# A change to a kernel

A Trainium2 kernel in raw Bass. Each change is traced through the code before it is run; then its result is given, and at the end why.

## The inputs

From the reference program:

~~~python
D_MODEL = 1024
BATCH = 1
SEQ = 128
DEPTH = 1
DEC_BATCH = 1
DEC_SEQ = 2048
PAST_LEN = 256
GRID_W = 64
MIX_WIDTH = D_MODEL
POOL_WINDOWS = (2, 4, 8, 16)
POOL_WIDTH = MIX_WIDTH // 4
POOL_GROUP = POOL_WIDTH // len(POOL_WINDOWS)
ATTN_WIDTH = MIX_WIDTH - POOL_WIDTH
N_HEADS = 6
HEAD_DIM = ATTN_WIDTH // (2 * N_HEADS)
V_DIM = 2 * HEAD_DIM
IN_WIDTH = POOL_WIDTH + 3 * ATTN_WIDTH
N_EXPERTS = 16
CAPACITY_FACTOR = 2
D_EXPERT = D_MODEL
ROPE_BASE = 10000.0
EPS = 1e-6
Q_BLOCK = 128
kernel_name = "hybrid_pool_diffattn_ec_moe_diffusion_step"
_drawn_inputs = setup_inputs
def setup_inputs(seed: int = 0) -> dict:
    key = jax.random.key(seed)
    ks = jax.random.split(key, 32)
    f32 = jnp.float32
    nrm = lambda k, shape, s: jax.random.normal(k, shape, f32) * s
    D = D_MODEL
    return {
        "x_prompt": nrm(ks[0], (BATCH, SEQ, D), 1.0),
        "x_sample": nrm(ks[1], (DEC_BATCH, DEC_SEQ, D), 1.0),
        "cache_k": nrm(ks[2], (DEC_BATCH, DEPTH, PAST_LEN, N_HEADS, 2, HEAD_DIM), 1.0),
        "cache_v": nrm(ks[3], (DEC_BATCH, DEPTH, PAST_LEN, N_HEADS, V_DIM), 1.0),
        "c": nrm(ks[4], (DEC_BATCH, D), 1.0),
        "c_ctx": nrm(ks[5], (D,), 1.0),
        "norm1_g": 1.0 + nrm(ks[6], (DEPTH, D), 0.02),
        "norm2_g": 1.0 + nrm(ks[7], (DEPTH, D), 0.02),
        "w_ada": nrm(ks[8], (DEPTH, D, 6 * D), 0.5 * D ** -0.5),
        "b_ada": nrm(ks[9], (DEPTH, 6 * D), 0.02),
        "w_in": nrm(ks[10], (DEPTH, D, IN_WIDTH), D ** -0.5),
        "q_norm_g": 1.0 + nrm(ks[11], (DEPTH, HEAD_DIM), 0.02),
        "k_norm_g": 1.0 + nrm(ks[12], (DEPTH, HEAD_DIM), 0.02),
        "lambda_q1": nrm(ks[13], (DEPTH, HEAD_DIM), 0.1),
        "lambda_k1": nrm(ks[14], (DEPTH, HEAD_DIM), 0.1),
        "lambda_q2": nrm(ks[15], (DEPTH, HEAD_DIM), 0.1),
        "lambda_k2": nrm(ks[16], (DEPTH, HEAD_DIM), 0.1),
        "subln_g": 1.0 + nrm(ks[17], (DEPTH, V_DIM), 0.02),
        "w_pool": nrm(ks[18], (DEPTH, len(POOL_WINDOWS), POOL_GROUP, POOL_GROUP), POOL_GROUP ** -0.5),
        "pool_scale": 1.0 + nrm(ks[19], (DEPTH, POOL_WIDTH), 0.1),
        "w_out": nrm(ks[20], (DEPTH, MIX_WIDTH, D), MIX_WIDTH ** -0.5),
        "w_router": nrm(ks[21], (DEPTH, D, N_EXPERTS), D ** -0.5),
        "w_gate": nrm(ks[22], (DEPTH, N_EXPERTS, D, D_EXPERT), D ** -0.5),
        "w_up": nrm(ks[23], (DEPTH, N_EXPERTS, D, D_EXPERT), D ** -0.5),
        "w_down": nrm(ks[24], (DEPTH, N_EXPERTS, D_EXPERT, D), D_EXPERT ** -0.5),
    }
def setup_inputs(seed=0):
    import zlib
    import numpy as np
    out = dict(_drawn_inputs(seed))
    spreads = {}
    factors = {'cache_k': 6.348,
     'cache_v': 5.296,
     'norm1_g': 2.875,
     'norm2_g': 8.0,
     'q_norm_g': 8.0,
     'k_norm_g': 3.16,
     'lambda_q1': 8.0,
     'lambda_k1': 8.0,
     'lambda_q2': 8.0,
     'lambda_k2': 8.0,
     'subln_g': 8.0,
     'pool_scale': 4.328}
    for name, (base, spread) in spreads.items():
        noise = np.random.default_rng([zlib.crc32(name.encode()), seed]).standard_normal(out[name].shape)
        drawn = base * np.exp(spread * noise) if base else spread * noise
        out[name] = __import__('jax').numpy.asarray(drawn.astype(out[name].dtype))
    for name, factor in factors.items():
        out[name] = (out[name] * factor).astype(out[name].dtype)
    return out
~~~

## The kernel

This version passes the check below. Parts that the changes do not touch are left out, as marked.

~~~python
from contextlib import ExitStack
import numpy as np
import concourse.bass as bass
from concourse import mybir
F32 = mybir.dt.float32
F32R = mybir.dt.float32r
BF16 = mybir.dt.bfloat16
U32 = mybir.dt.uint32
ALU = mybir.AluOpType
ACT = mybir.ActivationFunctionType
AX = mybir.AxisListType.X
P = 128
D = 1024
KD = D // P
T = 2048
TP = 128
NS = T // P
NT = NS + 1
PAST = 256
NPAST = PAST // P
H = 6
# ... lines 22 to 24 left out
KEYS = PAST + T
GRID_W = 64
EPS = 1e-6
LAMBDA_INIT = 0.2
NE = 16
CAP = 2 * T // NE
CAPP = 2 * TP // NE
SLOTS = CAPP + CAP
# ... lines 33 to 42 left out
def stage_condition(nc, g, io):
# ... lines 44 to 47 left out
    with ExitStack() as ctx:
        def sb(name, shape, dt=F32):
            return ctx.enter_context(nc.sbuf_tensor(name, shape, dt))
# ... lines 51 to 69 left out
        ps_t = ctx.enter_context(nc.psum_tensor("a_ps_t", [P, 4, 512], F32))
        ps_p = ctx.enter_context(nc.psum_tensor("a_ps_p", [P, 2, 512], F32))
        ps_m = ctx.enter_context(nc.psum_tensor("a_ps_m", [P, 512], F32))
        ps_ab = ctx.enter_context(nc.psum_tensor("a_ps_ab", [P, 512], F32))
# ... lines 74 to 141 left out
        def _(act):
# ... lines 143 to 154 left out
            nc.scalar.copy(wp[:, 0], wp_raw[:]).then_inc(wp_hi, 1)
            for q, (n0, nt) in enumerate(GROUPS):
# ... lines 157 to 165 left out
                for fc in range(2):
# ... lines 167 to 169 left out
                    nc.scalar.copy(dst, ps_p[:, fc, 0:nt * P]).then_inc(p_done, 1)
        @block.vector
        def _(dve):
            dve.wait_ge(c_in, 32)
            nc.vector.tensor_copy(cT[:], c_raw[:].rearrange("p b k -> p k b")).then_inc(c_packed, 1)
            def mod_rows(s):
# ... lines 176 to 178 left out
                nc.vector.tensor_tensor(mod[:, 512 * s:512 * s + 512], ps_m[0:2, :], mod[:, 512 * s:512 * s + 512],
                                        ALU.add).then_inc(mod_done, 1)
            def means(q):
                n0, nt = GROUPS[q]
                dve.wait_ge(ss_done, n0 + nt)
                nc.vector.tensor_scalar(ms[:, n0:n0 + nt], ss[:, n0:n0 + nt], 1.0 / D, EPS, ALU.mult,
                                        ALU.add).then_inc(ms_done, 1)
            def scale_x(q):
                n0, nt = GROUPS[q]
                dve.wait_ge(rinv_done, q + 1)
                for n in range(n0, n0 + nt):
                    nc.vector.tensor_scalar(xt[:, n % 8, :], xt[:, n % 8, :], rinv[:, n:n + 1], None,
                                            ALU.mult).then_inc(xn_done, 1)
# ... lines 192 to 199 left out
            nc.vector.scalar_tensor_tensor(g1row[:], mod[:, D:2 * D], 1.0, g1row[:], ALU.add,
                                           ALU.mult).then_inc(a1_done, 1)
# ... lines 202 to 206 left out
            for q, (n0, nt) in enumerate(GROUPS):
# ... lines 208 to 214 left out
                for k in range(KD):
# ... lines 216 to 218 left out
                    nc.vector.tensor_scalar(h32[:, k % 2, 0:w], ps_t[:, k % 4, 0:w], ab[:, 0, k, b:b + 1],
                                            ab[:, 1, k, b:b + 1], ALU.mult, ALU.add).then_inc(h32_done, 1)
# ... lines 221 to 230 left out
        def _(pe):
            def ada(s):
# ... lines 233 to 235 left out
                for k in range(KD):
                    mm = nc.tensor.matmul(ps_m[0:2, :], scT[:, k, :], slab[:, s % 2, k, :], start=(k == 0),
                                          stop=(k == KD - 1))
                mm.then_inc(slab_used, 1)
# ... lines 240 to 244 left out
            for v, rows in enumerate((g1row, mod)):
                for k in range(KD):
                    o = 2 * (KD * v + k)
                    mm = nc.tensor.matmul(ps_ab[:, o:o + 2], rows[:, k * P:k * P + P], g.ident[0:2, 0:2],
                                          start=True, stop=True)
            mm.then_inc(ab_ready, 1)
            for q, (n0, nt) in enumerate(GROUPS):
                w = nt * P
                pe.wait_ge(xn_done, n0 + nt)
                for k in range(KD):
                    if KD * q + k >= 4:
                        pe.wait_ge(h32_done, KD * q + k - 3)
                    for j in range(nt):
                        mm = nc.tensor.transpose(ps_t[:, k % 4, j * P:j * P + P],
                                                 xt[:, (n0 + j) % 8, k * P:k * P + P], g.ident[:])
                    mm.then_inc(xT_ready, 1)
# ... lines 261 to 265 left out
                for fc in range(2):
                    if q:
                        pe.wait_ge(p_done, 2 * (q - 1) + fc + 1)
                    for k in range(KD):
                        for a, b in ((0, 0), (0, 1), (1, 0)):
                            mm = nc.tensor.matmul(ps_p[:, fc, 0:w], wp[:, a, k, fc * P:fc * P + P],
                                                  hg[:, q % 2, 0:nt, b, k, :], start=(k == 0 and a + b == 0),
                                                  stop=(k == KD - 1 and a == 1))
                    mm.then_inc(p_ready, 1)
                if q < 4:
                    ada(FIRST + 2 * q + 1)
def stage_pool(nc, g, io):
# ... lines 278 to 280 left out
    with ExitStack() as ctx:
        def sb(name, shape, dt=F32):
            return ctx.enter_context(nc.sbuf_tensor(name, shape, dt))
# ... lines 284 to 293 left out
        cat = sb("cat_p", [P, 2, 4, 2, P], F32R)
# ... lines 295 to 301 left out
        cat_saved = [sem("p_cat_saved0"), sem("p_cat_saved1")]
# ... lines 303 to 309 left out
        def _(sp):
# ... lines 311 to 325 left out
            for n, (q, fc) in enumerate(JOBS):
                sp.wait_ge(cat_lo, n + 1)
                nt = 4 if q < 4 else 1
                sp.dma_start(g.cat[4 * q:4 * q + nt, :, fc].rearrange("t p l c -> p t l c"),
                             cat[:, n % 2, 0:nt].bitcast(F32)).then_inc(cat_saved[n % 2], 16)
# ... lines 331 to 336 left out
        def _(dve):
# ... lines 338 to 343 left out
            for src, out, n in ((g.pT, pooled, T), (g.pTp, pooled_p, TP)):
                e = n + 2 * PAD
                for fc in range(2):
# ... lines 347 to 352 left out
                    else:
                        linked(nc.vector.tensor_tensor(sums[:, 1, 2:e - 1], sums[:, 0, 1:e - 2], sums[:, 0, 3:e],
                                                       ALU.add))
                        linked(nc.vector.tensor_tensor(sums[:, 2, 4:e - 3], sums[:, 1, 2:e - 5], sums[:, 1, 6:e - 1],
                                                       ALU.add))
                        linked(nc.vector.tensor_tensor(sums[64:P, 0, 8:e - 8], sums[64:P, 2, 4:e - 12],
                                                       sums[64:P, 2, 12:e - 4], ALU.add))
                        ends = ((0, 2), (64, 0))
                    for r, s in ends:
                        for side, at in ((0, PAD), (1, e - 2 * PAD)):
                            linked(nc.vector.tensor_tensor(sums[r:r + 64, s, at:at + PAD],
                                                           sums[r:r + 64, s, at:at + PAD],
                                                           edge[r:r + 64, fc, side, :], ALU.mult))
                        ins = nc.vector.scalar_tensor_tensor(out[r:r + 64, fc, :], sums[r:r + 64, s, PAD:PAD + n],
                                                             inv_w[r:r + 64, fc:fc + 1], x[r:r + 64, PAD:PAD + n],
                                                             ALU.mult, ALU.subtract)
                        ins.then_inc(pooled_done, 1)
                    dve.wait_ge(pooled_done, 2 * (fc + 1) + (4 if n == TP else 0))
            for n, (q, fc) in enumerate(JOBS):
                nt = 4 if q < 4 else 1
                dve.wait_ge(cat_hi, n + 1)
                nc.vector.scalar_tensor_tensor(cat[:, n % 2, 0:nt, 1, :],
                                               ps[:, n % 4, 0:nt * P].rearrange("p (t c) -> p t c", c=P),
                                               pscale[:, fc:fc + 1], cat[:, n % 2, 0:nt, 0, :].bitcast(F32),
                                               ALU.mult, ALU.subtract).then_inc(cat_lo, 1)
            dve.wait_ge(trig_in, 16 * 7)
            for v in range(2):
                for j in range(4):
                    nc.vector.tensor_tensor(tabs[:, :, v, j, :], trig[:, v],
                                            gains[:, v, j // 2:j // 2 + 1, :].broadcast_to([P, NT, HD]),
                                            ALU.mult).then_inc(tabs_done, 1)
        @block.scalar
        def _(act):
            act.wait_ge(small_in, 48)
            for n, (q, fc) in enumerate(JOBS):
                nt = 4 if q < 4 else 1
                act.wait_ge(mm_done, n + 1)
                if n >= 2:
                    act.wait_ge(cat_saved[n % 2], 16 * (n // 2))
                nc.scalar.activation(cat[:, n % 2, 0:nt, 0, :], ps[:, n % 4, 0:nt * P].rearrange("p (t c) -> p t c", c=P),
                                     ACT.Copy, scale=pscale[:, fc:fc + 1]).then_inc(cat_hi, 1)
# ... lines 394 to 403 left out
class Slot:
    def __init__(self, h, i, j=None, odd=0, first=None):
# ... lines 406 to 408 left out
        self.par = ref % 2
        self.prev_par = 1 - self.par if ref else 0
        self.zero = j is None and i == 0
        self.front, self.back, self.qkv, self.kq = kinds(h, ref)
def kinds(h, i):
    front = None if h < 1 or h > H else ("prompt" if i == NS else "sample")
    if i:
        back = None if h < 1 or h > H else "sample"
    else:
        back = "prompt" if h >= 2 else None
    return front, back, h < H, (h < H if i else 1 <= h <= H)
def all_steps():
    return [(h, i) for h in range(H + 1) for i in range(NT)] + [(H + 1, 0)]
class Event:
    def __init__(self, sem, per, par=None, sync=None):
        self.sem, self.par, self.sync = sem, par, sync
# ... lines 425 to 439 left out
    def wait(self, eng, s, k=0):
        value = self.before(s) + k
        if isinstance(value, int):
            if value > 0:
                eng.wait_ge(self.sem, value)
        else:
            assert self.start[(s.h, s.first)] + (self.per[(s.h, s.first)] if s.odd else 0) + k > 0
            eng.wait_ge(self.sem, value)
            if self.sync and eng is self.sync[0]:
                eng.sem_inc(self.sync[1], 1)
def run_steps(eng, h, body):
    first = 3 if h <= 1 else 1
    for i in range(first):
        body(Slot(h, i))
    with eng.Fori(0, (NS - 1 - first) // 2) as j:
        for odd in range(2):
            body(Slot(h, None, j, odd, first))
    for i in range(NS - 1, NT):
        body(Slot(h, i))
def stage_heads(nc, g, io, outs):
    GROUPS = ((0, 1024), (1024, 2048), (2048, KEYS))
    BLOCKS = KEYS // P
# ... lines 462 to 467 stand in the diff
            return ctx.enter_context(nc.sbuf_tensor(name, shape, dt))
        def sem(name):
            sems.append(ctx.enter_context(nc.semaphore(name)))
            return sems[-1]
        sync_passed = sem("sync_passed")
        def event(name, per, par=None):
            return Event(sem(name), per, par, (nc.sync, sync_passed))
        kT = sb("kT", [P, 2, 2, KEYS], F32R)
        kTp = sb("kTp", [P, 2, 2, P], F32R)
        v = sb("v", [P, 2, BLOCKS, P])
        vp = sb("vp", [P, 2, P])
# ... lines 479 to 491 left out
        qT_out = sb("qT_out", [P, 2, 4 * P], F32R)
        qT = sb("qT", [P, 2, 4 * P], F32R)
        qTp = sb("qTp", [P, 2, 4 * P], F32R)
# ... lines 495 to 499 left out
        on = sb("on", [P, P])
        cat = sb("cat_h", [P, 2, 2, P], F32R)
# ... lines 502 to 512 left out
        oss = sb("oss", [P, 1])
        oms = sb("oms", [P, 1])
        orr = sb("orr", [P, 1])
# ... lines 516 to 521 left out
        sg = sb("sg", [P, 1])
        ps_s = ctx.enter_context(nc.psum_tensor("ps_s", [P, 5 * 512], F32))
        ps_t = ctx.enter_context(nc.psum_tensor("ps_t", [P, 2, 512], F32))
        ps_m = ctx.enter_context(nc.psum_tensor("ps_m", [P, 512], F32))
        qT_dram = nc.dram_tensor("qT_d", (2, NS, P, 4 * P), F32).ap()
        def on_front(n_s, n_p):
            return lambda h, i, front, back, qkv, kq: {"sample": n_s, "prompt": n_p, None: 0}[front]
        def on_back(n_s, n_p):
            return lambda h, i, front, back, qkv, kq: {"sample": n_s, "prompt": n_p, None: 0}[back]
        def on_qkv(n):
            return lambda h, i, front, back, qkv, kq: n if qkv else 0
        def on_kq(n):
            return lambda h, i, front, back, qkv, kq: n if kq else 0
# ... lines 535 to 540 left out
        aT_act, aT_dve = event("aT_act", on_back(ACT_COPIES, 1)), event("aT_dve", on_back(5 - ACT_COPIES, 0))
        o_done, o_sq_done, oms_done, orr_done, on_done, oT_ready, o_hi, o_lo = (
            event(n, on_back(1, 1)) for n in ("o_done", "o_sq_done", "oms_done", "orr_done", "on_done", "oT_ready", "o_hi", "o_lo"))
        cat_saved = [event(f"cat_saved{q}", on_back(16, 16), q) for q in range(2)]
        qkv_ready, qk_copied, v_copied = (event(n, on_qkv(1)) for n in ("qkv_ready", "qk_copied", "v_copied"))
        hT_in = [event(f"hT_in{q}", on_qkv(16), q) for q in range(2)]
# ... lines 547 to 549 left out
        sin_done, hi_done, kq_ready, kq_copied = (event(n, on_kq(2)) for n in ("sin_done", "qk_hi", "kq_ready", "kq_copied"))
        qT_saved = [event(f"qT_saved{q}", lambda h, i, f, b, qkv, kq: 16 if kq and i else 0, q) for q in range(2)]
        qT_in = [event(f"qT_in{q}", on_front(16, 0), q) for q in range(2)]
        w_in, w_hi, w_lo = sem("w_in_h"), sem("w_hi"), sem("w_lo")
        past_in, past_hi, past_lo, past_ready, past_copied, ctx_saved = (
            sem(n) for n in ("past_in", "past_hi", "past_lo", "past_ready", "past_copied", "ctx_saved"))
# ... lines 556 to 558 left out
        def groups_of(kind):
            return GROUPS if kind == "sample" else ((0, P),)
        @block.sync
        def _(sp):
            def loads(t, prior):
                if t.qkv:
                    if prior is not None:
                        qkv_ready.wait(sp, prior, 1 if t.zero else 0)
                    sp.dma_start(hT[:, t.par].bitcast(F32).rearrange("p l k c -> p (l k c)"),
                                 g.hT[bass.ds(t.i, 1)].rearrange("o p c -> (o p) c")).then_inc(hT_in[t.par].sem, 16)
                if t.front == "sample":
                    if prior is not None:
                        s_ready.wait(sp, prior, 0)
                    if t.j is None and t.i < 2:
                        saver = Slot(t.h - 1, t.i + 1)
                        qT_saved[saver.par].wait(sp, saver, 16)
                    else:
                        for q in range(2):
                            sp.wait_ge(qT_saved[q].sem, qT_saved[q].start[(t.h, 0)])
# ... lines 578 to 580 left out
                if t.qkv:
                    if prior is not None:
                        if t.zero:
                            return
                        cos_done.wait(sp, prior, 1 if prior.kq else 0)
                        sin_done.wait(sp, prior, 2 if prior.kq else 0)
                    load_tab(t)
            def load_tab(t):
                sp.dma_start(tab[:, t.par].rearrange("p v j c -> p (v j c)"),
                             g.tabs[:, bass.ds(t.i, 1)].rearrange("p o c -> p (o c)")).then_inc(tab_in[t.par].sem, 16)
            def load_weights(h):
                if h:
                    sp.wait_ge(w_hi, h)
                    sp.wait_ge(w_lo, h)
# ... lines 595 to 614 left out
            def body(s):
                if s.zero and s.h < H:
# ... lines 617 to 622 left out
                if s.zero and s.h + 1 < H:
                    load_weights(s.h + 1)
                if s.zero and s.kq:
# ... lines 626 to 628 left out
                    v_copied.wait(sp, s)
                    sp.dma_start(outs["ctx_v"][0, 0, :, s.h - 1], vp[:, (s.h - 1) % 2]).then_inc(ctx_saved, 16)
                    if s.h < H:
                        load_tab(s)
                if s.kq and not s.zero:
                    kq_copied.wait(sp, s, 1)
                    sp.dma_start(qT_dram[s.h % 2, bass.ds(s.i - 1, 1)].rearrange("o p c -> (o p) c"),
                                 qT_out[:, s.par].bitcast(F32)).then_inc(qT_saved[s.par].sem, 16)
                if s.back:
                    o_lo.wait(sp, s, 1)
                    tile, head = (NS, s.h - 2) if s.zero else (s.i - 1, s.h - 1)
                    sp.dma_start(g.cat[bass.ds(tile, 1), :, 2 + head].rearrange("o p l c -> (o p) l c"),
                                 cat[:, s.par].bitcast(F32)).then_inc(cat_saved[s.par].sem, 16)
            for h in range(H + 1):
                run_steps(sp, h, body)
            s = Slot(H + 1, 0)
            o_lo.wait(sp, s, 1)
            sp.dma_start(g.cat[NS, :, 2 + H - 1], cat[:, 0].bitcast(F32)).then_inc(cat_saved[0].sem, 16)
            for ev in cat_saved + qT_saved:
                sp.wait_ge(ev.sem, ev.total)
            sp.wait_ge(ctx_saved, 32 * H)
        @block.tensor
        def _(pe):
            def scores(s, c):
                head = s.h - 1
                if c == 0:
                    if s.front == "sample":
                        qT_in[s.par].wait(pe, s, 16)
                    else:
                        kq_copied.wait(pe, s)
                    if s.zero:
                        kq_copied.wait(pe, s)
                        pe.wait_ge(past_copied, s.h)
                for n, (lo, hi) in enumerate(groups_of(s.front)):
                    if c == 1 and s.front == "sample":
                        exp_done.wait(pe, s, n + 1)
                    elif s.front == "sample" and not s.zero:
# ... lines 666 to 668 left out
                    stationary = qT[:, s.par] if s.front == "sample" else qTp[:, head % 2]
                    at = lo if s.front == "sample" else 1024 * c
                    for half in range(2):
                        lhs = stationary[:, (2 * c + half) * P:(2 * c + half + 1) * P]
                        for x in range(lo, hi, 512):
                            y = min(x + 512, hi)
                            keys = kT[:, head % 2, c, x:y] if s.front == "sample" else kTp[:, head % 2, c, :]
                            mm = nc.tensor.matmul(ps_s[:, at + x - lo:at + y - lo], lhs, keys, start=(half == 0),
                                                  stop=(half == 1))
                    mm.then_inc(s_ready.sem, 1)
            def turn(s, n):
                blocks = TGROUPS[n] if s.back == "sample" else [0]
                src = e[:, s.prev_par, 0] if s.back == "sample" else ep[:, 0]
                mixed.wait(pe, s, n + 1)
                if n == 0:
# ... lines 684 to 692 stand in the diff
                mm.then_inc(aT_ready.sem, 1)
            def weighted(s, n):
                head = s.h - 1 if s.back == "sample" else s.h - 2
                blocks = TGROUPS[n] if s.back == "sample" else [0]
                if n < ACT_COPIES:
                    aT_act.wait(pe, s, n + 1)
                else:
                    aT_dve.wait(pe, s, n - ACT_COPIES + 1)
                if n == 0:
                    qk_copied.wait(pe, s)
                    v_copied.wait(pe, s)
                    o_done.wait(pe, s)
                for m, b in enumerate(blocks):
                    vals = v[:, head % 2, b, :] if s.back == "sample" else vp[:, head % 2, :]
                    last = BLOCKS - 1 if s.back == "sample" else 0
                    mm = nc.tensor.matmul(ps_m[:, 0:P], aT[:, n % 2, m * P:m * P + P], vals, start=(b == 0),
                                          stop=(b == last))
                mm.then_inc(pv_part.sem, 1)
            def attention_back(s):
                if s.back == "prompt":
                    turn(s, 0)
                    weighted(s, 0)
                    return
                turn(s, 0)
                turn(s, 1)
                for n in range(5):
# ... lines 719 to 742 stand in the diff
                        mm = nc.tensor.transpose(ps_t[:, 0, (NPAST * c + t) * P:(NPAST * c + t + 1) * P],
                                                 past_parts[:, t, c].rearrange("p l d -> p (l d)"), g.ident[:])
                mm.then_inc(past_ready, 1)
            def turn_kq(s):
# ... lines 747 to 753 stand in the diff
                        mm = nc.tensor.transpose(ps_t[:, 1, (2 * c + half) * P:(2 * c + half + 1) * P],
                                                 parts[:, c, half:half + 2, :].rearrange("p l d -> p (l d)"),
# ... lines 756 to 761 stand in the diff
                for c in range(2):
                    mm = nc.tensor.transpose(ps_t[:, 0, c * P:c * P + P],
                                             parts[:, 2 + c, 0:2, :].rearrange("p l d -> p (l d)"), g.ident[:])
# ... lines 765 to 777 stand in the diff
                if s.back:
                    attention_back(s)
# ... lines 780 to 792 stand in the diff
        @block.scalar
        def _(act):
            def copy_turned(s, n):
                aT_ready.wait(act, s, n + 1)
                pv_part.wait(act, s, max(n - 1, 0))
                w_ = 4 * P if s.back == "sample" else P
                nc.scalar.copy(aT[:, n % 2, 0:w_], ps_t[:, n % 2, 0:w_]).then_inc(aT_act.sem, 1)
            def exps(s, c):
                negm_done.wait(act, s, c + 1)
                aT_ready.wait(act, s, 0)
                coef_done.wait(act, s, 0)
                for n, (lo, hi) in enumerate(groups_of(s.front)):
                    if s.front == "sample":
# ... lines 806 to 808 left out
                    nc.scalar.activation(out, src, ACT.Exp, bias=negm[:, s.par, c:c + 1], scale=HD ** -0.5,
                                         accum_out=acc).then_inc(exp_done.sem, 1)
            def body(s):
                if s.back:
                    for n in range(ACT_COPIES if s.back == "sample" else 1):
                        copy_turned(s, n)
                if s.front:
                    exps(s, 0)
                if s.zero and s.h < H:
                    act.wait_ge(w_in, 48 * (s.h + 1))
                    qkv_ready.wait(act, s)
                    nc.scalar.copy(w[:, 0], w_raw[:].rearrange("p k c n -> p k (c n)")).then_inc(w_hi, 1)
# ... lines 821 to 823 left out
                    nc.scalar.copy(past_parts[:, :, :, 0, :].bitcast(F32R), past[:]).then_inc(past_hi, 1)
                if s.back:
                    o_done.wait(act, s, 1)
                    nc.scalar.activation(o_sq[:], o[:], ACT.Square, accum_out=oss[:]).then_inc(o_sq_done.sem, 1)
                if s.kq:
                    rot_done.wait(act, s, 1)
                    kq_ready.wait(act, s)
                    nc.scalar.copy(parts[:, :, 0, :].bitcast(F32R), rot[:]).then_inc(hi_done.sem, 1)
                    nc.scalar.copy(parts[:, 0:2, 2, :].bitcast(F32R), rot[:, 0:2, :]).then_inc(hi_done.sem, 1)
                if s.front:
                    exps(s, 1)
                if s.qkv:
                    qkv_ready.wait(act, s, 1)
                    if s.kq:
                        qkn_done.wait(act, s, 1)
                    nc.scalar.copy(qk[:].rearrange("p j d -> p (j d)"), ps_m[:, 0:2 * P]).then_inc(qk_copied.sem, 1)
                    if s.j is None and s.i == NS:
                        dst = vp[:, s.h % 2, :]
                        if s.h >= 2:
                            act.wait_ge(ctx_saved, 32 * (s.h - 1))
# ... lines 844 to 864 stand in the diff
            for h in range(H + 1):
                run_steps(act, h, body)
            body(Slot(H + 1, 0))
        @block.gpsimd
        def _(pool):
            def body(s):
                if s.kq:
                    ms_done.wait(pool, s, 1)
                    nc.gpsimd.tensor_tensor(r4[:], ms4[:], g.nhalf[:, 0:4], ALU.pow).then_inc(r4_done.sem, 1)
                    qkn_done.wait(pool, s, 1)
                    tab_in[s.prev_par].wait(pool, s, 0)
                    t = tab[:, s.prev_par]
                    nc.gpsimd.tensor_tensor(cosp[:], qkn[:], t[:, 0], ALU.mult).then_inc(cos_done.sem, 1)
                    def halves(x, b):
                        return x.rearrange("p j (a b c) -> p (j a) b c", a=2, b=2)[:, :, b, :]
                    for b in range(2):
                        nc.gpsimd.tensor_tensor(halves(sinp[:], b), halves(qkn[:], 1 - b), halves(t[:, 1], b),
                                                ALU.mult).then_inc(sin_done.sem, 1)
                    cos_done.wait(pool, s, 1)
                    sin_done.wait(pool, s, 2)
                    hi_done.wait(pool, s)
                    lo_done.wait(pool, s)
# ... lines 887 to 899 stand in the diff
        @block.vector
        def _(dve):
            def coefficient(s):
                exp_done.wait(dve, s)
                sums = l3[:, s.prev_par] if s.back == "sample" else l3p[:, :, 0:1]
                o_done.wait(dve, s)
                nc.vector.tensor_reduce(l[:], sums, AX, ALU.add).then_inc(l_sum.sem, 1)
                l_sum.wait(dve, s, 1)
                nc.vector.reciprocal(rl[:], l[:]).then_inc(l_rec.sem, 1)
                l_rec.wait(dve, s, 1)
                mixed.wait(dve, s)
                nc.vector.scalar_tensor_tensor(coef[:], l[:, 0:1], rl[:, 1:2], neglam[:], ALU.mult,
                                               ALU.mult).then_inc(coef_done.sem, 1)
                coef_done.wait(dve, s, 1)
            def mix(s, n):
                if s.back == "sample":
# ... lines 916 to 919 left out
                nc.vector.scalar_tensor_tensor(a, b, coef[:], a, ALU.mult, ALU.add).then_inc(mixed.sem, 1)
            def maximum(s, c, n):
                lo, hi = groups_of(s.front)[n]
                at = lo if s.front == "sample" else 1024 * c
                per = len(groups_of(s.front))
                s_ready.wait(dve, s, per * c + n + 1)
                nc.vector.tensor_reduce(mx[:, c, n:n + 1], ps_s[:, at:at + hi - lo], AX, ALU.max).then_inc(mx_part.sem, 1)
            def negate(s, c):
                per = len(groups_of(s.front))
# ... lines 929 to 932 left out
                nc.vector.tensor_scalar(negm[:, s.par, c:c + 1], mxc[:, c:c + 1], -HD ** -0.5, None,
                                        ALU.mult).then_inc(negm_done.sem, 1)
            def copy_turned(s, n):
# ... lines 936 to 938 left out
                nc.vector.tensor_copy(aT[:, n % 2, 0:w_], ps_t[:, n % 2, 0:w_]).then_inc(aT_dve.sem, 1)
            def body(s):
                if s.back:
                    coefficient(s)
                    mix(s, 0)
                    if s.back == "sample":
                        mix(s, 1)
                if s.front:
                    maximum(s, 0, 0)
                if s.back == "sample":
                    mix(s, 2)
                if s.front:
                    for n in range(1, len(groups_of(s.front))):
                        maximum(s, 0, n)
                    negate(s, 0)
                if s.back == "sample":
                    mix(s, 3)
                    mix(s, 4)
                if s.kq:
                    qk_copied.wait(dve, s)
                    sq_sum.wait(dve, s)
                    nc.vector.tensor_tensor(qk2[:], qk[:], qk[:], ALU.mult).then_inc(sq_done.sem, 1)
                    sq_done.wait(dve, s, 1)
                    nc.vector.tensor_reduce(sq4[:], qk2[:], AX, ALU.add).then_inc(sq_sum.sem, 1)
                    sq_sum.wait(dve, s, 1)
                    r4_done.wait(dve, s)
                    nc.vector.tensor_scalar(ms4[:], sq4[:], 1.0 / HD, EPS, ALU.mult, ALU.add).then_inc(ms_done.sem, 1)
                if s.back == "sample":
                    for n in range(ACT_COPIES, 5):
                        copy_turned(s, n)
                if s.zero and s.h < H:
                    dve.wait_ge(w_hi, s.h + 1)
                    nc.vector.tensor_tensor(w[:, 1], w_raw[:].rearrange("p k c n -> p k (c n)"),
                                            w[:, 0].bitcast(F32), ALU.subtract).then_inc(w_lo, 1)
                    dve.wait_ge(past_hi, s.h + 1)
                    nc.vector.tensor_tensor(past_parts[:, :, :, 1, :].bitcast(F32R), past[:],
                                            past_parts[:, :, :, 0, :], ALU.subtract).then_inc(past_lo, 1)
                if s.kq:
                    r4_done.wait(dve, s, 1)
                    cos_done.wait(dve, s)
                    sin_done.wait(dve, s)
                    nc.vector.tensor_tensor(qkn[:], qk[:], r4[:].rearrange("p (j o) -> p j o", o=1).broadcast_to([P, 4, HD]),
                                            ALU.mult).then_inc(qkn_done.sem, 1)
                if s.back:
                    pv_part.wait(dve, s, 5 if s.back == "sample" else 1)
                    on_done.wait(dve, s)
# ... lines 985 to 1006 stand in the diff
            pairs = lam_in[:].rearrange("p (a b) d -> p a b d", b=2)
            nc.vector.tensor_tensor(lam_prod[:], pairs[:, :, 0, :], pairs[:, :, 1, :], ALU.mult).then_inc(lam_step, 1)
            dve.wait_ge(lam_step, 1)
            nc.vector.tensor_reduce(lam2[:], lam_prod[:], AX, ALU.add).then_inc(lam_step, 1)
            dve.wait_ge(lam_step, 3)
            nc.vector.tensor_tensor(neglam[:], lam_e[:, 1:2], lam_e[:, 0:1], ALU.subtract).then_inc(lam_step, 1)
            dve.wait_ge(lam_step, 4)
            nc.vector.tensor_scalar(neglam[:], neglam[:], -LAMBDA_INIT, None, ALU.add).then_inc(lam_step, 1)
            nc.vector.tensor_scalar(sg[:], sg_raw[:], 1.0 - LAMBDA_INIT, None, ALU.mult).then_inc(lam_step, 1)
            dve.wait_ge(lam_step, 6)
            for h in range(H + 1):
                run_steps(dve, h, body)
            body(Slot(H + 1, 0))
# ... lines 1020 to 1022 left out
def stage_output(nc, g, io, outs):
    LOOP_FROM, LOOP_PAIRS = 3, 6
    sems = []
    with ExitStack() as ctx:
        def sb(name, shape, dt=F32):
            return ctx.enter_context(nc.sbuf_tensor(name, shape, dt))
# ... lines 1029 to 1035 left out
        cat = sb("cat_o", [P, 2, KD, 2, P], F32R)
# ... lines 1037 to 1050 left out
        ps_y = ctx.enter_context(nc.psum_tensor("ps_y", [P, 2, 2, 512], F32))
        ps_t = ctx.enter_context(nc.psum_tensor("o_ps_t", [P, 2, 512], F32))
        ps_l = ctx.enter_context(nc.psum_tensor("ps_l", [P, 512], F32))
# ... lines 1054 to 1076 left out
        def _(sp):
# ... lines 1078 to 1081 left out
            def tile_of(t):
                return bass.ds(t, 1)
            def load(t, par, prompt, before):
                hold(y_ready, t - 1)
                sp.dma_start(cat[:, par].bitcast(F32).rearrange("p k l c -> p (k l c)"),
                             g.cat[tile_of(t)].rearrange("o p k l c -> (o p) (k l c)")).then_inc(cat_in[par], 16)
# ... lines 1088 to 1122 left out
        def _(pe):
            def turn(t, par):
                wait_positive(pe, h2_done, t + 1)
                wait_positive(pe, h2T_done, 2 * t)
                for half in range(2):
                    for k in range(4 * half, 4 * half + 4):
                        mm = nc.tensor.transpose(ps_t[:, half, (k % 4) * P:(k % 4) * P + P], h2[:, par, k * P:k * P + P],
                                                 g.ident[:])
                    mm.then_inc(h2T_ready, 1)
            def logits(t, par):
# ... lines 1133 to 1135 left out
                for k in range(KD):
                    mm = nc.tensor.matmul(ps_l[:, 0:NE], h2T[:, k, :], w_router[:, k, :], start=(k == 0),
                                          stop=(k == KD - 1))
                mm.then_inc(logits_ready, 1)
            def body(t, par, prompt, before):
# ... lines 1141 to 1146 left out
                for k in range(KD):
                    for a, b in ((0, 0), (0, 1), (1, 0)):
                        for half in range(2):
                            mm = nc.tensor.matmul(ps_y[:, par, half, :], cat[:, par, k, a, :],
# ... lines 1151 to 1154 left out
                mm.then_inc(y_ready, 1)
# ... lines 1156 to 1162 left out
        def _(dve):
# ... lines 1164 to 1168 left out
            for b in range(2):
                nc.vector.scalar_tensor_tensor(rows[:, b, 2, :], rows[:, b, 2, :], 1.0, g2[:], ALU.add,
                                               ALU.mult).then_inc(rows_made, 1)
            dve.wait_ge(rows_made, 2)
            def softmax(t):
# ... lines 1174 to 1177 left out
                nc.vector.tensor_scalar(nmax[:], lmax[:], -1.0, None, ALU.mult).then_inc(nmax_done, 1)
# ... lines 1179 to 1182 left out
                nc.vector.tensor_scalar(dst, lexp[:], lrec[:], None, ALU.mult).then_inc(aff_done, 1)
            def body(t, par, prompt, before):
                wait_positive(dve, x1_saved[par], 16 * before)
                wait_positive(dve, y_ready, t + 1)
                for half in range(2):
                    sl = slice(512 * half, 512 * half + 512)
                    nc.vector.tensor_tensor(x1[:, par, sl], ps_y[:, par, half, :], rows[:, prompt, 0, sl],
                                            ALU.mult).then_inc(gated, 1)
                wait_positive(dve, x_in[par], 16 * before + 16)
                wait_positive(dve, gated, 2 * t + 2)
                nc.vector.tensor_tensor(x1[:, par, :], x1[:, par, :], xt[:, par, :], ALU.add).then_inc(x1_done, 1)
# ... lines 1194 to 1196 left out
                nc.vector.tensor_scalar(ms[:, par:par + 1], ss[:, par:par + 1], 1.0 / D, EPS, ALU.mult,
                                        ALU.add).then_inc(ms_done, 1)
# ... lines 1199 to 1201 left out
                nc.vector.scalar_tensor_tensor(h2[:, par, :], x1[:, par, :], rinv[:, par:par + 1],
                                               rows[:, prompt, 2, :], ALU.mult, ALU.mult).then_inc(scaled, 1)
                wait_positive(dve, scaled, t + 1)
                nc.vector.tensor_tensor(h2[:, par, :], h2[:, par, :], rows[:, prompt, 1, :], ALU.add).then_inc(h2_done, 1)
# ... lines 1206 to 1208 left out
        def _(act):
            for k in range(KD):
                act.wait_ge(wraw_in[k % 2], 16 * (k // 2 + 1))
                nc.scalar.copy(w[:, 0, k, :], w_raw[:, k % 2, :]).then_inc(whi, 1)
# ... lines 1213 to 1216 left out
            def copies(t):
                wait_positive(act, logits_ready, t)
                for half in range(2):
                    wait_positive(act, h2T_ready, 2 * t + half + 1)
                    nc.scalar.copy(h2T[:, 4 * half:4 * half + 4, :],
                                   ps_t[:, half, :].rearrange("p (k c) -> p k c", c=P)).then_inc(h2T_done, 1)
# ... lines 1223 to 1234 left out
        def _(pool):
            def body(t, par, prompt, before):
                wait_positive(pool, ms_done, t + 1)
                wait_positive(pool, scaled, t - 1)
                nc.gpsimd.tensor_tensor(rinv[:, par:par + 1], ms[:, par:par + 1], g.nhalf[:, 0:1],
                                        ALU.pow).then_inc(rinv_done, 1)
            run_tiles(pool, body)
def stage_select(nc, g):
    BITS = 30
    sems = []
    with ExitStack() as ctx:
        def sb(name, shape, dt=F32):
            return ctx.enter_context(nc.sbuf_tensor(name, shape, dt))
# ... lines 1248 to 1293 left out
        def _(dve):
# ... lines 1295 to 1298 left out
            with dve.Fori(0, BITS) as r:
# ... lines 1300 to 1305 left out
                nc.vector.tensor_scalar(drop[:].rearrange("p b e -> p (b e)"), ps_c[:, 0:2 * NE], float(CAP),
                                        bit_f[:], ALU.is_lt, ALU.mult).then_inc(dropped, 1)
# ... lines 1308 to 1312 left out
                nc.vector.tensor_scalar(bit_f[:], bit_f[:], 0.5, None, ALU.mult).then_inc(halved, 1)
# ... lines 1314 to 1375 left out
def stage_experts(nc, g, io, outs):
# ... lines 1377 to 1380 left out
    with ExitStack() as ctx:
        def sb(name, shape, dt=F32):
            return ctx.enter_context(nc.sbuf_tensor(name, shape, dt))
# ... lines 1384 to 1406 left out
        ps_d = ctx.enter_context(nc.psum_tensor("ps_d", [P, 3, 512], F32))
        ps_x = ctx.enter_context(nc.psum_tensor("ps_x", [P, 512], F32))
        raw_in = [sem(f"raw_in{q}") for q in range(RAW)]
        w_hi, w_lo, slab_done = sem("e_whi"), sem("e_wlo"), sem("slab_done")
# ... lines 1411 to 1479 left out
        def _(pe):
# ... lines 1481 to 1498 left out
            def body(e, more):
                for s in range(SLABS):
# ... lines 1501 to 1503 left out
                    if s < 8:
# ... lines 1505 to 1507 left out
                        for f in range(2):
                            for k in range(KD):
                                for a, b in ((0, 0), (0, 1), (1, 0)):
                                    mm = nc.tensor.matmul(bank[:, f, 0:SLOTS], w_view(s, a)[:, k, f * P:f * P + P],
# ... lines 1512 to 1516 left out
                    else:
                        half, rows = (s - 8) // 2, (s - 8) % 2
                        wait_positive(pe, hid_lo, 4 * e + 2 + 2 * rows)
                        for m, (c0, wd) in enumerate(TILES):
                            if rows == 0:
                                wait_positive(pe, y_done, 6 * e + 3 * half + m + 1 - 3)
                            for kk in range(4):
                                k = 4 * rows + kk
                                for a, b in ((0, 0), (0, 1), (1, 0)):
                                    mm = nc.tensor.matmul(ps_d[:, m, :], hid[:, a, k, c0:c0 + wd], w_view(s, b)[:, kk, :],
# ... lines 1527 to 1547 left out
        def _(act):
# ... lines 1549 to 1557 left out
            def turned(e, k):
# ... lines 1559 to 1581 left out
        def _(dve):
# ... lines 1583 to 1618 left out
            def turned(e, k):
# ... lines 1620 to 1664 left out
def build(nc, io, outs, stop=None):
# ... lines 1666 to 1668 left out
    g.cat = nc.dram_tensor("cat_d", (NT, P, KD, 2, P), F32).ap()
    g.tabs = nc.dram_tensor("tabs_d", (P, NT, 8 * HD), F32).ap()
    g.h2 = nc.dram_tensor("h2_d", (NT * P, D), F32).ap()
    with ExitStack() as ctx:
        def sb(name, shape, dt=F32):
            return ctx.enter_context(nc.sbuf_tensor(name, shape, dt))
        g.ident = sb("ident", [P, P])
        g.nhalf = sb("nhalf", [P, 4])
# ... lines 1677 to 1735 left out
~~~

## The check

Each version is built for the chip and then run in the instruction-level simulator with its race detector on. The run must end, and the outputs must be finite and agree with the reference within bounds. A version can fail by a data race, a semaphore race, a deadlock, NaN or inf, wrong values, a read of memory that it has not written, or a refusal by the build. The simulator fills memory that was never written with NaN and refuses most reads of bytes that still belong to an earlier tile.

## Change 1, to the kernel above

~~~diff
--- before.py
+++ after.py
@@ -462,6 +462,7 @@
     TGROUPS = [list(range(b, min(b + 4, BLOCKS))) for b in range(0, BLOCKS, 4)]
     ACT_COPIES = 3
     W3 = 3 * P
+    EARLY = KD - 1
     sems = []
     with ExitStack() as ctx:
         def sb(name, shape, dt=F32):
@@ -684,9 +685,8 @@
                     kq_copied.wait(pe, s)
                     aT_dve.wait(pe, s)
                     aT_act.wait(pe, s)
-                elif n == 1:
                     o_lo.wait(pe, s)
-                else:
+                elif n >= 2:
                     aT_act.wait(pe, s, n - 1)
                 for m, b in enumerate(blocks):
                     mm = nc.tensor.transpose(ps_t[:, n % 2, m * P:m * P + P], src[:, b * P:b * P + P], g.ident[:])
@@ -719,24 +719,27 @@
                     weighted(s, n)
                     if n + 2 < 5:
                         turn(s, n + 2)
-            def project(s):
-                hT_in[s.par].wait(pe, s, 16)
-                if s.zero:
-                    pe.wait_ge(w_hi, s.h + 1)
-                    pe.wait_ge(w_lo, s.h + 1)
-                qk_copied.wait(pe, s)
-                v_copied.wait(pe, s)
-                o_done.wait(pe, s, 1 if s.back else 0)
-                for k in range(KD):
+            def project(s, ks):
+                if ks[0] == 0:
+                    hT_in[s.par].wait(pe, s, 16)
+                    if s.zero:
+                        pe.wait_ge(w_hi, s.h + 1)
+                        pe.wait_ge(w_lo, s.h + 1)
+                    qk_copied.wait(pe, s)
+                    v_copied.wait(pe, s)
+                    o_done.wait(pe, s, 1 if s.back else 0)
+                for k in ks:
                     for a, b in ((0, 0), (0, 1), (1, 0)):
                         mm = nc.tensor.matmul(ps_m[:, 0:W3], hT[:, s.par, a, k, :], w[:, b, k, :],
                                               start=(k == 0 and a + b == 0), stop=(k == KD - 1 and a == 1))
-                mm.then_inc(qkv_ready.sem, 1)
+                if ks[-1] == KD - 1:
+                    mm.then_inc(qkv_ready.sem, 1)
             def turn_past(s):
                 pe.wait_ge(past_hi, s.h + 1)
                 pe.wait_ge(past_lo, s.h + 1)
                 kq_copied.wait(pe, s)
                 aT_dve.wait(pe, s)
+                o_lo.wait(pe, s)
                 aT_act.wait(pe, s, 1 if s.back else 0)
                 for t in range(NPAST):
                     for c in range(2):
@@ -747,7 +750,6 @@
                 hi_done.wait(pe, s, 2)
                 lo_done.wait(pe, s, 1)
                 kq_copied.wait(pe, s)
-                o_lo.wait(pe, s)
                 aT_dve.wait(pe, s, 1 if s.back == "sample" else 0)
                 for c in range(2):
                     for half in range(2):
@@ -756,6 +758,7 @@
                                                  g.ident[:])
                 mm.then_inc(kq_ready.sem, 1)
                 aT_dve.wait(pe, s, 2 if s.back == "sample" else 0)
+                o_lo.wait(pe, s)
                 aT_act.wait(pe, s, {"sample": ACT_COPIES, "prompt": 1, None: 0}[s.back])
                 if s.zero and s.h < H:
                     pe.wait_ge(past_copied, s.h + 1)
@@ -765,13 +768,13 @@
                 mm.then_inc(kq_ready.sem, 1)
             def turn_out(s):
                 on_done.wait(pe, s, 1)
-                if s.kq:
-                    kq_copied.wait(pe, s, 1)
-                else:
-                    aT_dve.wait(pe, s, 1 if s.back == "sample" else 0)
-                    o_lo.wait(pe, s)
-                    kq_copied.wait(pe, s)
-                nc.tensor.transpose(ps_t[:, 1, 0:P], on[:], g.ident[:]).then_inc(oT_ready.sem, 1)
+                kq_copied.wait(pe, s)
+                o_lo.wait(pe, s)
+                aT_dve.wait(pe, s, 2 if s.back == "sample" else 0)
+                aT_act.wait(pe, s, ACT_COPIES if s.back == "sample" else 1)
+                if s.zero and s.h < H:
+                    pe.wait_ge(past_copied, s.h + 1)
+                nc.tensor.transpose(ps_t[:, 0, 2 * P:3 * P], on[:], g.ident[:]).then_inc(oT_ready.sem, 1)
             def body(s):
                 if s.front:
                     scores(s, 0)
@@ -780,13 +783,15 @@
                 if s.front:
                     scores(s, 1)
                 if s.qkv:
-                    project(s)
+                    project(s, range(EARLY))
                 if s.zero and s.h < H:
                     turn_past(s)
                 if s.kq:
                     turn_kq(s)
                 if s.back:
                     turn_out(s)
+                if s.qkv:
+                    project(s, range(EARLY, KD))
             for h in range(H + 1):
                 run_steps(pe, h, body)
             body(Slot(H + 1, 0))
@@ -844,21 +849,6 @@
                     else:
                         dst = v[:, s.h % 2, bass.ds(NPAST + s.i, 1), :].rearrange("p o c -> p (o c)")
                     nc.scalar.copy(dst, ps_m[:, 2 * P:3 * P]).then_inc(v_copied.sem, 1)
-                if s.kq:
-                    kq_ready.wait(act, s, 1)
-                    if s.zero:
-                        qdst, kdst = qTp[:, (s.h - 1) % 2, :], kTp[:, (s.h - 1) % 2]
-                    else:
-                        qT_saved[s.par].wait(act, s)
-                        qdst = qT_out[:, s.par, :]
-                        kdst = kT[:, s.h % 2, :, bass.ds(PAST + P * (s.i - 1), P)]
-                    nc.scalar.copy(qdst, ps_t[:, 1, :]).then_inc(kq_copied.sem, 1)
-                    kq_ready.wait(act, s, 2)
-                    nc.scalar.copy(kdst, ps_t[:, 0, 0:2 * P].rearrange("p (c n) -> p c n", c=2)).then_inc(kq_copied.sem, 1)
-                if s.back:
-                    oT_ready.wait(act, s, 1)
-                    cat_saved[s.par].wait(act, s, 0)
-                    nc.scalar.activation(cat[:, s.par, 0, :], ps_t[:, 1, 0:P], ACT.Copy, scale=sg[:]).then_inc(o_hi.sem, 1)
             act.wait_ge(lam_step, 2)
             nc.scalar.activation(lam_e[:], lam2[:], ACT.Exp).then_inc(lam_step, 1)
             act.wait_ge(lam_step, 6)
@@ -887,13 +877,14 @@
                     if not s.zero and s.h:
                         pool.wait_ge(ctx_saved, 32 * s.h)
                     nc.gpsimd.tensor_tensor(rot[:], cosp[:], sinp[:], ALU.add).then_inc(rot_done.sem, 1)
+                if s.back:
+                    oms_done.wait(pool, s, 1)
+                    nc.gpsimd.tensor_tensor(orr[:], oms[:], g.nhalf[:, 0:1], ALU.pow).then_inc(orr_done.sem, 1)
+                if s.kq:
                     hi_done.wait(pool, s, 1)
                     rot_done.wait(pool, s, 1)
                     nc.gpsimd.tensor_tensor(parts[:, :, 1, :].bitcast(F32R), rot[:], parts[:, :, 0, :],
                                             ALU.subtract).then_inc(lo_done.sem, 1)
-                if s.back:
-                    oms_done.wait(pool, s, 1)
-                    nc.gpsimd.tensor_tensor(orr[:], oms[:], g.nhalf[:, 0:1], ALU.pow).then_inc(orr_done.sem, 1)
             for h in range(H + 1):
                 run_steps(pool, h, body)
             body(Slot(H + 1, 0))
@@ -985,22 +976,41 @@
                     o_sq_done.wait(dve, s)
                     nc.vector.tensor_scalar(o[:], ps_m[:, 0:P], rl[:, 0:1], None, ALU.mult).then_inc(o_done.sem, 1)
                 if s.front:
-                    for n in range(len(groups_of(s.front))):
+                    maximum(s, 1, 0)
+                if s.back:
+                    o_sq_done.wait(dve, s, 1)
+                    orr_done.wait(dve, s)
+                    nc.vector.tensor_scalar(oms[:], oss[:], 1.0 / P, EPS, ALU.mult, ALU.add).then_inc(oms_done.sem, 1)
+                if s.front:
+                    for n in range(1, len(groups_of(s.front))):
                         maximum(s, 1, n)
                     negate(s, 1)
+                if s.back:
+                    orr_done.wait(dve, s, 1)
+                    oT_ready.wait(dve, s)
+                    nc.vector.tensor_scalar(on[:], o[:], orr[:], None, ALU.mult).then_inc(on_done.sem, 1)
                 if s.zero and s.h < H:
                     dve.wait_ge(past_ready, s.h + 1)
                     nc.vector.tensor_copy(kT[:, s.h % 2, :, 0:PAST], ps_t[:, 0, :].rearrange("p (c n) -> p c n", c=2)
                                           ).then_inc(past_copied, 1)
+                if s.kq:
+                    kq_ready.wait(dve, s, 1)
+                    if s.zero:
+                        qdst, kdst = qTp[:, (s.h - 1) % 2, :], kTp[:, (s.h - 1) % 2]
+                    else:
+                        qT_saved[s.par].wait(dve, s)
+                        qdst = qT_out[:, s.par, :]
+                        kdst = kT[:, s.h % 2, :, bass.ds(PAST + P * (s.i - 1), P)]
+                    nc.vector.tensor_copy(qdst, ps_t[:, 1, :]).then_inc(kq_copied.sem, 1)
+                    kq_ready.wait(dve, s, 2)
+                    nc.vector.tensor_copy(kdst, ps_t[:, 0, 0:2 * P].rearrange("p (c n) -> p c n", c=2)).then_inc(kq_copied.sem, 1)
                 if s.back:
-                    o_sq_done.wait(dve, s, 1)
-                    orr_done.wait(dve, s)
-                    nc.vector.tensor_scalar(oms[:], oss[:], 1.0 / P, EPS, ALU.mult, ALU.add).then_inc(oms_done.sem, 1)
-                    orr_done.wait(dve, s, 1)
-                    oT_ready.wait(dve, s)
-                    nc.vector.tensor_scalar(on[:], o[:], orr[:], None, ALU.mult).then_inc(on_done.sem, 1)
+                    oT_ready.wait(dve, s, 1)
+                    cat_saved[s.par].wait(dve, s, 0)
+                    turned = ps_t[:, 0, 2 * P:3 * P]
+                    nc.vector.tensor_scalar(cat[:, s.par, 0, :], turned, sg[:], None, ALU.mult).then_inc(o_hi.sem, 1)
                     o_hi.wait(dve, s, 1)
-                    nc.vector.scalar_tensor_tensor(cat[:, s.par, 1, :], ps_t[:, 1, 0:P], sg[:],
+                    nc.vector.scalar_tensor_tensor(cat[:, s.par, 1, :], turned, sg[:],
                                                    cat[:, s.par, 0, :].bitcast(F32), ALU.mult,
                                                    ALU.subtract).then_inc(o_lo.sem, 1)
             dve.wait_ge(lam_loaded, 16 * 5)
~~~

### Trace

1. Hunks in order.
- `EARLY = KD - 1` is 7.
- `turn`: the `o_lo` wait moves from n == 1 to n == 0, and n >= 2 keeps `aT_act`.
- `project` is split into `range(7)` and `range(7, 8)`; it touches bank `ps_m` and `qkv_ready`.
- `turn_past` gains `o_lo.wait(pe, s)`.
- `turn_kq`: the `o_lo` wait moves from before the bank 1 transposes to before those in bank 0.
- `turn_out`: the output goes from `ps_t[:, 1, 0:P]` to `ps_t[:, 0, 2 * P:3 * P]`, and its waits are rewritten.
- PE body: the last projection block comes after `turn_out`.
- ACT loses the q/k copies and the `cat` hi write.
- Pool: `orr` moves ahead of the lo subtraction.
- DVE: `oms` and `on` move earlier, and it takes the q/k copies and the `cat` hi write.

2. `turn`. For n = 0 (bank 0) the waits are prior `kq_copied`, `aT_dve`, `aT_act` and now `o_lo`, which releases the old output in bank 0. For n = 1 (bank 1) there is no wait of its own. Its earlier readers are the q copy and an aT copy, and the n = 0 waits cover both. n = 2, 3, 4 wait `aT_act` 1, 2, 3. Each bank is released before reuse.

3. Split projection. The group in `ps_m[:, 0:W3]` starts at k = 0 and stops at k = 7. Between the halves PE writes only `ps_t`. Does another matmul clear the open group's bits? The Trainium skill's PSUM page confines a first matmul's clearing to its own bank, and `ps_m` is a bank of its own. `weighted` uses `ps_m`, but it ran earlier in the step, and `o_done.wait(pe, s, 1 if s.back else 0)` covers its read. `mm.then_inc(qkv_ready.sem, 1)` fires only in the call that ends at k = 7, so the count stays one per step.

4. Can the late `qkv_ready` hang anything? Before it, PE needs `hi_done` 2, `lo_done` 1, `on_done` 1 and, in a zero step, `past_copied`.
- ACT issues both hi copies before it waits `qkv_ready.wait(act, s, 1)`.
- Pool issues `rot`, then `orr` (needs `oms_done`), then lo.
- DVE issues `oms` after `maximum(s, 1, 0)`, which needs `scores(s, 1)`. PE issues that before projecting.
- `oms` needs the ACT square, which sits before `exps(s, 1)`.
- DVE issues `on` before the past copy and before the q/k copies.
- The wait on `qkv_ready` in the ACT zero branch uses k = 0, so it concerns earlier steps only.
No cycle appears.

5. `turn_past` and `turn_kq`. `turn_past` fills bank 0 and waits prior `o_lo` and `kq_copied`, so the old output and k columns are free. The bank 1 half of `turn_kq` loses `o_lo`, which bank 1 no longer needs. `aT_dve` 1 in a sample step covers the n = 3 copy. That is enough to begin writing bank 1.

6. `turn_out` at h = 1, i = 1, the first step with both `kq` and a sample `back`. The last transposes of `turn_kq` write `ps_t[:, 0, 0:2 * P]` and raise `kq_ready` to the step's 2. DVE answers with:
`kq_ready.wait(dve, s, 2)` and `nc.vector.tensor_copy(kdst, ps_t[:, 0, 0:2 * P]...)`.
PE goes on to `nc.tensor.transpose(ps_t[:, 0, 2 * P:3 * P], on[:], ...)`. Columns 0 to 255 and 256 to 383 are disjoint, but each `ps_t[:, x]` is 512 fp32, exactly one 2 KiB bank, and both accesses span all 128 partitions. Is the PE write ordered against the DVE read?

7. The waits of `turn_out`, one by one.
- `on_done.wait(pe, s, 1)`: DVE signals this before either q/k copy, so it says nothing about the k copy.
- `kq_copied.wait(pe, s)`: k is 0, so it counts earlier steps only. The removed line `kq_copied.wait(pe, s, 1)` covered the q copy in bank 1, the bank then used.
- `o_lo.wait(pe, s)`: earlier steps.
- `aT_dve` 2 and `aT_act` 3: attention copies, before the q/k copies.
- `past_copied`: zero steps only, and also before the q/k copies.
None requires this step's second `kq_copied`. In the other direction, DVE waits `oT_ready.wait(dve, s, 1)` only after the k copy. The read and the write are unordered both ways.

8. Does disjointness of columns excuse it? The PSUM page states that a TensorE write and a VectorE read in one bank × quadrant collide even at disjoint columns, raise an error and give the reader wrong data. The ordering must therefore be by bank. Here it is missing at every step with `kq` and `back`: h = 1, i = 1 to 16; the zero steps from h = 2 to h = H; and sample steps to h = 5. The middle looped steps add only register-valued counts with the same k = 0.

9. Could timing keep them apart? PE may finish its output transpose while DVE is still copying the 512 columns of q from bank 1. If DVE is ahead, its k copy starts when `kq_ready` 2 arrives, just as PE proceeds to the output transpose. Nothing in the lines fixes the outcome.

10. Remaining DVE places. The `cat` hi write waits `oT_ready` 1 and `cat_saved[s.par]`; lo then waits `o_hi` 1. `sg` is settled by `dve.wait_ge(lam_step, 6)` before the steps. Each DVE operation has at most one PSUM tensor, and the F32R outputs are SBUF. `qT_saved[s.par].wait(dve, s)` moves with the q copy, so `qT_out` is not overwritten early. SP, PE and `scores` consume `kq_copied` by count, and one engine still produces both increments.

11. Pool and small tiles. lo keeps its `hi_done` and `rot_done` waits. `orr` is written after `oms_done` 1, which DVE issues after the previous `on` read it. `oms` waits prior `orr_done`; `on` waits prior `oT_ready`. These close.

12. Weighing. The split projection, the wait graph and the moved scalars hold. The one fault found is in bank 0 of `ps_t`: the output transpose on PE against the k copy on DVE, first met at h = 1, i = 1, with no semaphore between them. The forecast is a PSUM bank conflict reported as a data race; the remaining doubt is whether the detector judges by bank when the columns are disjoint.

Verdict before the run: it fails with a data race (chance of passing: 22 in 100).

### Result

The version failed with a data race.

~~~text
PsumBankConflict: PSUM bank conflict (core 0): DVE READ(ps_t) and the earlier PE WRITE(ps_t) both use PSUM bank 5, partitions 0-31, and nothing orders them: the earlier instruction is PE instruction #1144 and engine DVE is only synchronized with PE instructions through #1143.
Prior Instruction I-2990 :  PE Matmult wait:S[aT_act]>=3 out=[dt.float32@ps_t_set+256:[[1024, 128], [1, 128]]] in=[dt.float32@ident_set:[[128, 128], [1, 128]], dt.float32@on_set:[[128, 128], [1, 128]]] start_tensor_calc=True stop_tensor_calc=True is_transpose=True tile_size=(128, 128) tile_position=(0, 0)  update:S[oT_ready]++1
Current Instruction I-9596 : DVE TensorCopy wait:S[kq_ready]>=36 out=[dt.float32r@kT_set+4864:[[9216, 128], [2304, 2], [1, 128]]] in=[dt.float32@ps_t_set:[[1024, 128], [1, 256]]]  update:S[kq_copied]++1
~~~

## Trying a fix

Steps 6 to 8 found this. PE #1144 is the output transpose into `ps_t_set+256`; the DVE k copy awaits `kq_ready` 36 and knows PE only through #1143. Both use bank 5. A repair must make `turn_out` require this step's second `kq_copied`.

~~~diff
--- before.py
+++ after.py
@@ -769,5 +769,5 @@
             def turn_out(s):
                 on_done.wait(pe, s, 1)
-                kq_copied.wait(pe, s)
+                kq_copied.wait(pe, s, 2 if s.kq else 0)
                 o_lo.wait(pe, s)
                 aT_dve.wait(pe, s, 2 if s.back == "sample" else 0)
~~~

With count 2 the k copy, and the q copy before it, finish before PE writes the output into bank 0. The DVE copies need only `kq_ready`, which PE raises earlier, and `qT_saved` from earlier steps, so the new wait closes no cycle. Steps without `kq` keep count 0. The remaining risk is a second fault hidden behind the first, in the moved scalars, the late projection or a left-out line; the printed waits show none. Chance of passing: 84 in 100.

The patched version passed the check.

The pass confirms the cure: count 2 orders the whole bank, and no chip run was made. It gives up the overlap of the k copy (and the q copy, if still pending) with `turn_out` and with the last projection block, which follows `turn_out` in PE order. "A repair must make `turn_out` require this step's second `kq_copied`" is too strict: returning the output to bank 1 behind count 1 would also keep it off the k copy's bank, but it would undo the move. "need only `kq_ready`" is false: in DVE order both copies also follow `on`, hence `orr_done` 1, and in zero steps with h < H `past_ready`. PE has issued what those need before `turn_out`.

## Why change 1 failed

The rule comes from the Trainium skill's PSUM page: a TensorE write and a VectorE read in one bank × quadrant need ordering even at disjoint columns. Before the change the output went to bank 1 behind the first count of `kq_copied`, while the k columns were read from bank 0. On a chip the overlap would do harm: the page gives `PSUM_COLLISION`, status 1004 and wrong reads. No chip run is shown.

The trace in hindsight. Steps 6 to 8 decided it. The predicted first step, h = 1, i = 1, agrees with the message. Output offset 4864 is 4608 + 256, so h is odd and i = 1. `kq_ready` 36 is 32 for h = 0, 2 for h = 1, i = 0, and 2 more.

Step 2 is false in "there is no wait of its own" for n = 1: `mixed.wait(pe, s, n + 1)` runs for every n, so n = 1 waits for two mixes. It has no bearing on the bank release, which the n = 0 waits do cover.

The doubt left in step 12 is settled: the detector judges by bank, since it reports bank 5 for column ranges 0 to 255 and 256 to 383. The pass of the patched version settles that the missing order was the only fault the check finds in this change.

To carry over. When a PE output is moved into another PSUM bank, list every read and write by another engine that may be pending in that bank on the 32-partition quadrants it writes, disjoint columns included. Check that each is ordered before or after the output by some wait. Where the output must follow an access of the current step, some wait must cover that access's completion, by its own count or by a later one that implies it, since here a wait with k = 0 covers earlier steps only.
